# A change to a kernel

A Trainium2 kernel in raw Bass for eight cores. Each change is traced through the code before it is run; then its result is given, and at the end why.

## The inputs

From the reference program:

~~~python
D_MODEL = 2048
BATCH = 1
SEQ = 8192
DEPTH = 2
MEM_LEN = 256
HEAD_DIM = 128
N_MIX_HEADS = D_MODEL // HEAD_DIM
MEM_HEADS = 4
MEM_W = MEM_HEADS * HEAD_DIM
ATTN_GROUPS = ((128, 1), (512, 4), (2048, 16))
ATTN_HEADS = N_MIX_HEADS - MEM_HEADS
HEADS_PER_GROUP = ATTN_HEADS // len(ATTN_GROUPS)
ATTN_W = ATTN_HEADS * HEAD_DIM
ATTN_OUT_W = HEADS_PER_GROUP * HEAD_DIM
BLK = 128
SGU_GROUPS = ATTN_HEADS
SGU_GROUP_DIM = HEAD_DIM
SGU_W = SGU_GROUPS * SGU_GROUP_DIM
SGU_CHUNK = 128
ROT_DIM = HEAD_DIM // 4
ROPE_THETA = 500000.0
FFN_HIDDEN = ((8 * D_MODEL // 3 + 255) // 256) * 256
NORM_EPS = 1e-6
LN_EPS = 1e-5
NEG_INF = -1e30
kernel_name = 'hybrid_dilated_attn_gmlp_memory_trunk'
def setup_inputs(seed: int = 0) -> dict:
    key = jax.random.key(seed)
    ks = jax.random.split(key, 24)
    n_a = (DEPTH + 1) // 2
    n_b = DEPTH // 2
    def dense(k, shape, fan_in):
        return jax.random.normal(k, shape, jnp.float32) * (fan_in ** -0.5)
    def gain(k, shape):
        return 1.0 + 0.02 * jax.random.normal(k, shape, jnp.float32)
    def small(k, shape):
        return 0.02 * jax.random.normal(k, shape, jnp.float32)
    x = jax.random.normal(ks[0], (BATCH, SEQ, D_MODEL), jnp.float32)
    mem = jax.random.normal(ks[1], (BATCH, MEM_LEN, D_MODEL), jnp.float32)
    offset = jax.random.randint(ks[2], (BATCH, 1), 0, 4096, dtype=jnp.int32)
    positions = offset + jnp.arange(SEQ, dtype=jnp.int32)[None, :]
    return {
        'x': x,
        'mem': mem,
        'positions': positions,
        'mix_norm': gain(ks[3], (DEPTH, D_MODEL)),
        'mem_norm': gain(ks[4], (DEPTH, D_MODEL)),
        'w_mem_kv': dense(ks[5], (DEPTH, D_MODEL, 2 * MEM_W), D_MODEL),
        'ffn_norm': gain(ks[6], (DEPTH, D_MODEL)),
        'w_gate': dense(ks[7], (DEPTH, D_MODEL, FFN_HIDDEN), D_MODEL),
        'w_up': dense(ks[8], (DEPTH, D_MODEL, FFN_HIDDEN), D_MODEL),
        'w_down': dense(ks[9], (DEPTH, FFN_HIDDEN, D_MODEL), FFN_HIDDEN),
        'attn_w_in': dense(ks[10], (n_a, D_MODEL, 3 * ATTN_W + MEM_W), D_MODEL),
        'attn_w_out': dense(ks[11], (n_a, ATTN_OUT_W + MEM_W, D_MODEL), ATTN_OUT_W + MEM_W),
        'sgu_w_in': dense(ks[12], (n_b, D_MODEL, 2 * SGU_W + MEM_W), D_MODEL),
        'sgu_ln_g': gain(ks[13], (n_b, SGU_W)),
        'sgu_ln_b': small(ks[14], (n_b, SGU_W)),
        'sgu_w_spatial': dense(ks[15], (n_b, SGU_GROUPS, SGU_CHUNK, SGU_CHUNK), SGU_CHUNK),
        'sgu_b_spatial': gain(ks[16], (n_b, SGU_GROUPS, SGU_CHUNK)),
        'sgu_w_out': dense(ks[17], (n_b, SGU_W + MEM_W, D_MODEL), SGU_W + MEM_W),
        'final_norm': gain(ks[18], (D_MODEL,)),
    }
~~~

## The kernel

This version passes the check below. Parts that the changes do not touch are left out, as marked.

~~~python
import heapq
import numpy as np
import concourse.bass as bass
import concourse.mybir as mybir
from contextlib import ExitStack
from concourse.bass_utils import run_bass_kernel_spmd
F32 = mybir.dt.float32
BF16 = mybir.dt.bfloat16
F16 = mybir.dt.float16
I32 = mybir.dt.int32
AF = mybir.ActivationFunctionType
ALU = mybir.AluOpType
NCORES = 8
TOK = 1024
DM = 2048
FF = 5632
HALO = 2688
EPS = 1e-6
LN_EPS = 1e-5
KB = 1024
BASE = 16512
ENGS = ("pe", "act", "dve", "pool", "sp")
GR = 32
class Op:
    __slots__ = ("eng", "ins", "wr", "dur", "deps", "raw", "prio", "slot", "cnt", "pos", "start",
                 "end", "cons", "after", "follow", "nd", "lat", "tbl", "waits", "sig", "clk", "ready")
class Prog:
# ... lines 28 to 34 left out
        self.prio = 0.0
# ... lines 36 to 43 left out
    def op(self, eng, ins, rd=(), wr=(), dur=0.3, slot=None, lat=0.12, tbl=None, prio=None, after=()):
        o = Op()
        o.eng, o.dur, o.slot, o.lat, o.tbl = eng, dur, slot, lat, tbl
        o.ins = ins if isinstance(ins, list) else [ins]
        o.wr = wr
        self.prio += 1.0
        o.prio = self.prio if prio is None else prio
# ... lines 51 to 80 left out
        o.after = list(after)
# ... lines 82 to 201 left out
    def build(self):
# ... lines 203 to 212 left out
        with ExitStack() as es:
            sems = {e: es.enter_context(nc.semaphore("s_" + e)) for e in ENGS}
# ... lines 215 to 237 left out
def dvet(n, acc=1):
    return 0.16 + n / acc / 960.0
class Buf:
# ... lines 241 to 253 left out
    def r(self, lo=0, hi=None):
        hi = self.n if hi is None else hi
        return ("S", self.off + lo * self.es, self.off + hi * self.es)
    def r3(self, nb, stride, lo, hi):
        return [("S", self.off + (b * stride + lo) * self.es, self.off + (b * stride + hi) * self.es) for b in range(nb)]
# ... lines 259 to 265 left out
NFF = FF // 128
DGROUPS = [(0, 14), (14, 16), (30, 14)]
# ... lines 268 to 277 left out
def build():
    nc = bass.Bass("TRN2", target_bir_lowering=False)
    P = Prog(nc)
    def din(name, shape, dt=F32):
        return nc.dram_tensor(name, list(shape), dt, kind="ExternalInput").ap()
# ... lines 283 to 290 left out
    gfin_d = din("gfin", [128, DM])
# ... lines 292 to 294 left out
    w1 = din("w1", [14, 128, 4096])
    wo1 = din("wo1", [8, 128, 4096])
    wgu = din("wgu", [88, 128, 4096])
    wd = din("wd", [2, 128, NFF * DM])
    lngb_d = din("lngb", [128, 24])
    bsp_d = din("bsp", [128, 1536])
    wst_d = din("wst", [128, 1536])
    y = nc.dram_tensor("y", [TOK, DM], F32, kind="ExternalOutput").ap()
# ... lines 303 to 308 stand in the diff
    arenas = [(nc.alloc_sbuf_tensor_at(f"units{i}", [128, n], F16, offset=BASE + lo), lo)
              for i, (lo, n) in enumerate(((0, 24 * KB), (112 * KB, 46 * KB + 384)))]
    def unit_arena(off):
        return arenas[off >= 112 * KB]
    xs = sb("xs", 48 * KB, 64 * KB, F32)
    hT = sb("hT", 56 * KB, 32 * KB)
    hT16 = sb("hT16", 56 * KB, 32 * KB, F16)
    Vh = sb("Vh", 0, 4 * HALO * 2)
# ... lines 317 to 324 left out
    stg = [sb(f"stg{i}", o_ * KB, 16 * KB) for i, o_ in enumerate((160, 144, 88))]
# ... lines 326 to 330 left out
    tcm = sb("tcm", 100 * KB, 4 * KB, F32)
    attnT = sb("attnT", 156 * KB, 16 * KB)
    SA = [[sb(f"SA{i}_{c}", o_ * KB, 4 * KB, F16) for c, o_ in enumerate(oo)] for i, oo in enumerate(((0, 4), (32, 36), (96, 104)))]
    TA = {a_: sb(f"TA{a_}", a_ * KB, 8 * KB, F16) for a_ in (128, 136, 144)}
    snA = [sb(f"snA{i}", int(o_ * KB), 2 * KB, F32) for i, o_ in enumerate((201.5, 8, 40, 88, 90))]
    rot = [sb(f"rot{i}", (176 + 2 * i) * KB, 2 * KB, F32) for i in range(2)]
    rta = sb("rta", 180 * KB, 2 * KB, F32)
    rbf = [sb(f"rbf{i}", (42 + i) * KB, KB) for i in range(2)]
    cjunk = sb("cjunk", 203 * KB + 512, 512, F32)
    hTq = sb("hTq", 0, 32 * KB, F16)
    Sq = [sb(f"Sq{i}", (128 + 8 * i) * KB, 8 * KB, F16) for i in range(3)]
    fring = [sb(f"fr{i}", o_ * KB, 8 * KB, F16) for i, o_ in enumerate((112, 184, 120, 192))]
    fT = [sb(f"ft{i}", o_ * KB, 8 * KB, F16) for i, o_ in enumerate((152, 160))]
    fst = [sb(f"fs{i}", 40 * KB + 2048 * i, 2048, F16) for i in range(4)]
# ... lines 345 to 350 stand in the diff
    Btab = sb("Btab", 32 * KB, 6 * KB, F32)
    wsT = sb("wsT", 200 * KB, 3 * KB, F16)
    onesh = sb("onesh", 188 * KB, 256, F16)
    tV = [sb(f"tV{i}", o_ * KB, 4 * KB, F16) for i, o_ in enumerate((200, 184, 188))]
    tU = sb("tU", 40 * KB, 8 * KB, F16)
    snv = sb("snv", 152 * KB, 32 * KB, F32)
    snapU = [sb(f"snu{i}", (192 + 2 * i) * KB, 2 * KB, F32) for i in range(4)]
    ut = [sb(f"ut{i}", o_ * KB, KB, F16) for i, o_ in enumerate((203, 38, 39))]
    mkt = sb("mkt", 52 * KB, 2 * KB, F16)
    mvt = sb("mvt", 54 * KB, 2 * KB)
    memKTs = [sb("memKT0", 172 * KB, 2048), sb("memKT1", 184 * KB, 2048, F16)]
    memVs = [sb("memV0", 174 * KB, 2048), sb("memV1", 186 * KB, 2048)]
    pts = [[sb(f"pt{l}_{i}", o_ * KB + 1024 * i, 1024) for i in range(3 - l)] for l, o_ in enumerate((182, 188))]
# ... lines 364 to 384 left out
    psall = nc.alloc_psum_tensor("psall", [128, 8, 512], F32)
    def bank(b):
        return psall[:, b, :]
    def bankb(b):
        return psall[:, b, :].bitcast(F16)
    def PB(b):
        return ("P", b)
# ... lines 392 to 396 left out
    vbf_h = nc.alloc_sbuf_tensor_at("validbf", [128, 32], BF16, offset=BASE + small.off + 128)
# ... lines 398 to 401 left out
    def kreg(k):
        return ("K", k)
    stat_i = [0]
    def stat():
        i = stat_i[0] % 96
        stat_i[0] += 1
        return small[STAT0 + i:STAT0 + i + 1], ("K", "st%d" % i)
    def pe(ins, rd, wr, n, cnt=None, **kw):
        c = len(ins) if cnt is None else cnt
# ... lines 411 to 418 stand in the diff
        return P.op("pool", f, rd, wr, mb / 0.33, slot=slot, **kw)
    class Ring:
        order = (112, 120, 128, 136)
        n = 0
        bufs = {}
        gen = {}
        def load(self, src, half=False, at=None):
# ... lines 426 to 428 left out
            key = (at, half)
            if key not in self.bufs:
                self.bufs[key] = sb(f"ring{at}_{int(half)}", at * KB, 8 * KB, F16 if half else BF16)
# ... lines 432 to 441 left out
    def proj(b, n, mms, rd, split=2):
# ... lines 443 to 465 left out
    def rot_tables():
# ... lines 467 to 469 left out
        for which, dst in ((0, tabS), (1, tabC)):
            src = tang
            if which == 1:
                dve(lambda v: v.tensor_scalar(out=tcm.ap, in0=tang.ap, scalar1=float(np.pi / 2), scalar2=None, op0=ALU.add),
                    [tang.r()], [tcm.r()], 1024)
                src = tcm
# ... lines 476 to 493 left out
    def rot_group(rt, rb_, n, ca, sa, treg, outs, defer=0):
        ta, ro = rta.ap[:, 0:n], rt.ap[:, 0:n]
        pr = P.prio + defer if defer else None
        def dve(f, rd, wr, n, acc=1):
            return P.op("dve", f, rd, wr, dvet(n, acc), prio=pr)
# ... lines 499 to 502 left out
        for q, (dst, dreg, view) in enumerate(outs):
            src = view(rb_.ap[32 * q:32 * q + 32, 0:n])
# ... lines 505 to 509 left out
    def norm_T(src_of, n, g0, keep_rs=None, own=None, halo=None, stage=None):
        if stage is not None:
            sid, sg, step, base = stage[0], stage[1], n, 0
        elif own is None:
            sid = (0, 1, 2, 0, 1)[st_i[0]]
            st_i[0] += 1
            sg, step, base = stg[sid], n, 0
        else:
            sid, sg, step, base = 6 + own, hT, TOK, own * n
# ... lines 519 to 528 left out
        def front(after=(), pre=True):
# ... lines 530 to 606 left out
        if key not in held:
# ... lines 608 to 618 left out
        def vunit(tt, part=None):
# ... lines 620 to 662 left out
        st = {}
        q, cc = QUAD[bi]
        for nm, tab, rep in (("C", tabC, repC), ("S", tabS, repS)):
# ... lines 666 to 734 left out
        sr = [q[c].r() for q in SA]
        out, x, y_, op, rd, wr = {
            1: (s3[0], hq3(1, 0), hq3(1, 1), ALU.add, hreg(1, 0) + hreg(1, 1), [sr[0]]),
            2: (s3[1], s3[0], hq3(0, 0), ALU.subtract, [sr[0]] + hreg(0, 0), [sr[1]]),
            3: (hq3(1, 0), hq3(0, 0), hq3(1, 0), ALU.subtract, hreg(0, 0) + hreg(1, 0), hreg(1, 0)),
            4: (s3[2], hq3(0, 1), s3[1], ALU.subtract, hreg(0, 1) + [sr[1]], [sr[2]])}[which]
# ... lines 741 to 743 left out
    def piece0(src, kind, arg):
# ... lines 745 to 747 left out
        T = TA[144 if p == 1 else (128, 136)[p % 2]]
        X, Y = (0, 1) if p % 2 == 0 else (1, 0)
        st = {}
# ... lines 751 to 758 left out
        def prod(b, W, blk, mv, first, last):
            f, rg = mv
            for h in range(2):
                lo = blk * 1024 + h * 512
                pe([(lambda t, k=k: t.matmul(bank(b), W[blk * 1024 + k * 128:blk * 1024 + k * 128 + 128], f(k), start=(first and k == 0),
                                             stop=(last and k == 7), skip_group_check=True)) for k in range(h * 4, h * 4 + 4)],
                   [W.r(lo, lo + 512)] + rg, [PB(b)], 512)
# ... lines 766 to 811 left out
        def f1():
            prod(X, w, 0, hA(0, 0), True, False)
            st["s1"] = snapshot(X)
        def f2():
            prod(Y, w, 3, hA(1, 0), True, True)
            out(0, 0, bank(Y), PB(Y), st["s1"])
        def f3():
            prod(X, T, 2, sA(1), False, False)
            st["s2"] = snapshot(X)
        def f4():
            prod(Y, T, 1, hA(0, 1), True, False)
            st["s7"] = snapshot(Y)
        def f5():
            prod(X, T, 0, sA(0), False, False)
            out(1, 1, bank(X), PB(X), st["s7"])
        def f6():
            prod(Y, T, 3, hA(1, 1), False, True)
            out(0, 1, bank(Y), PB(Y), st["s2"])
        def f7():
            prod(X, w, 2, sA(2), False, True)
            out(1, 0, bank(X), PB(X), None)
            if kind == "qk":
                rt, rb_ = st["rt"]
                outs = [target(c, th, 32) for c in range(2) for th in range(2)]
                rot_group(rt, rb_, 512, tabC[0:512], tabS[0:512], [tabC.r(0, 512), tabS.r(0, 512)], outs, 24 if arg[1] < 2 else 0)
# ... lines 837 to 844 left out
        kind, th, n = XB[bi]
# ... lines 846 to 861 left out
    v_, k_ = halo_units(0, n0[2], n0[3])
    run(v_ + k_)
    n2, no0 = xnorm(2), xnorm(6)
    d2 = n2[0]()
    no0[0](after=d2[3:])
    v_, k_ = halo_units(1, n1[2], n1[3])
    interleave(v_ + k_, no0[1])
    n3, no1 = xnorm(3), xnorm(7)
    d3 = n3[0]()
    no1[0](after=d3[3:])
    v_, k_ = halo_units(2, n2[2], n2[3])
# ... lines 873 to 875 left out
    nm = norm_T(lambda qd: memT_d[:, qd * 1024:(qd + 1) * 1024], 256, 64, keep_rs=rsm, stage=(4, stgm))
    n5 = norm_T(x_src(5), 128, 0, halo=5, stage=(5, stg5))
    v_, k_ = halo_units(3, n3[2], n3[3])
# ... lines 879 to 886 left out
        sl = slice(k * 256, (k + 1) * 256)
# ... lines 888 to 890 left out
    PV, PK, PO = 0, 2 * HALO, 4 * HALO
    G3, G2 = 2048, 2560
    def park_halo(lo, hi):
        for buf, base, o_, nm_ in ((Vh, 0, PV, "v"), (KTh, 2 * HALO, PK, "k")):
# ... lines 895 to 903 left out
        for buf, base, o_, nm_ in ((Vh, VPOS[i] * HALO, PV, "v"), (KTh, i * HALO, PK, "k")):
            spdma(lambda q, buf=buf, base=base, o_=o_: q.dma_start(out=buf[base:base + HALO], in_=park[:, o_ + i * HALO:o_ + (i + 1) * HALO]),
                  [kreg("pk%s%d" % (nm_, lo)) for lo in (0, G3, G2)], [buf.r(base, base + HALO)], f"pl{nm_}{i}", 0.7)
        dst = Vo.ap.rearrange("p (g r) -> p g r", g=3)[:, :, VPOS[i] * 1024:VPOS[i] * 1024 + 1024]
        src = park[:, PO:PO + 6144].rearrange("p (g r) -> p g r", g=3)[:, :, i * 1024:i * 1024 + 1024]
# ... lines 909 to 918 left out
    v_, k_ = halo_units(4, n4[2], n4[3])
# ... lines 920 to 923 left out
    v_, k_ = halo_units(5, n5[2], n5[3])
# ... lines 925 to 930 left out
    for which in (1, 2, 4, 3):
# ... lines 932 to 942 left out
    def mem_attn(layer, m, q_ap, q_reg, dst, dst_regs, late=False):
# ... lines 944 to 972 left out
    def mem0(m, th, late=False):
# ... lines 974 to 1061 left out
        todo = [(0, [g1_item(-1), g1_item(0), g1_item(7)], (masks[0:512], 1, 512))]
# ... lines 1063 to 1078 left out
    def x_load(t, after=()):
# ... lines 1080 to 1136 left out
        lo = ((tok // 512 * 2 + k // 8) * 8 + k % 8) * 512 + tok % 512
        return slice(lo, lo + n)
    def hq_r(k, tok, n):
        sl = hq_(k, tok, n)
# ... lines 1141 to 1143 left out
    def norm_tile(xn, t, g0, early, lo, hi=2048):
# ... lines 1145 to 1160 left out
    def quads(c):
        cs = slice(c * 128, (c + 1) * 128)
        a11, a12, a21, a22 = (quarter(th, hf)[:, :, cs] for th in range(2) for hf in range(2))
        s1, s2, s4 = (S3[i][:, :, cs] for i in range(3))
        def hr(th, hf):
            return [hq_r(hf * 8 + k, th * 512 + cs.start, 128) for k in range(8)]
        def sr(i):
            return [Sq[i].r(k * 512 + cs.start, k * 512 + cs.stop) for k in range(8)]
        def tt(out, x, y_, op, rd, wr):
            dve(lambda v: v.tensor_tensor(out=out, in0=x, in1=y_, op=op), rd, wr, 1024, 2)
# ... lines 1171 to 1202 left out
    sg_i = [0]
    sn_i = [0]
    def hq(hf, th):
        return (lambda k: hTq[hq_(hf * 8 + k, th * 512, 512)],
                [hq_r(hf * 8 + k, th * 512, 512) for k in range(8)])
    def sq_(i):
        return (lambda k: Sq[i][k * 512:(k + 1) * 512], [Sq[i].r()])
    def ffn(layer, tiles_done, half_done):
        bufs = {}
        nl = [0]
        live = {}
        todo_ = []
        done_ = set()
        def pump():
            prog = True
            while prog:
                prog = False
                held_ = []
                for e in list(todo_):
                    key, lo, hi, req, fn = e
                    if all(r in done_ for r in req) and not any(a < hi and lo < b for a, b in live.values()) \
                            and not any(a < hi and lo < b for a, b in held_):
                        todo_.remove(e)
                        live[key] = (lo, hi)
                        done_.add(key)
                        fn()
                        prog = True
                    else:
                        held_.append((lo, hi))
        def want(key, buf, lo, hi, req, fn):
            r = buf.r(lo, hi)
            todo_.append((key, r[1], r[2], req, fn))
        def retire(*keys):
            for k in keys:
# ... lines 1237 to 1243 stand in the diff
                pooldma(lambda g_, rb=rb, src=wgu[layer * NFF + nl[0]]: g_.dma_start(out=rb.ap, in_=src), [], [rb.r()], f"f{rslot(nl[0])}", 2.1)
                nl[0] += 1
        def tsum(p):
            w, T = bufs[p], fT[p % 2]
            dve(lambda v: v.tensor_tensor(out=T[0:2048], in0=w[1024:3072], in1=w[0:2048], op=ALU.subtract),
                [w.r(0, 3072)], [T.r(0, 2048)], 2048, 2)
            dve(lambda v: v.tensor_tensor(out=T[2048:3072], in0=w[2048:3072], in1=T[0:1024], op=ALU.subtract),
                [w.r(2048, 3072), T.r(0, 1024)], [T.r(2048, 3072)], 1024, 2)
            dve(lambda v: v.tensor_tensor(out=T[3072:4096], in0=w[3072:4096], in1=T[2048:3072], op=ALU.subtract),
                [w.r(3072, 4096), T.r(2048, 3072)], [T.r(3072, 4096)], 1024, 2)
        def take(pool, ctr):
            ctr[0] += 1
            return pool[ctr[0] % len(pool)]
        up_i = [0]
        def steps(p):
            w, T = bufs[p], fT[p % 2]
            X, Y, V = {0: (0, 1, 6), 1: (3, 4, 7), 2: (2, 5, 1)}.get(p, ((0, 1, 2), (3, 4, 5))[p % 2])
            sb_ = fst[p % 4]
            def prod(b, W, blk, mv, first, last):
                f, rg = mv
                pe([(lambda t, k=k: t.matmul(bank(b), W[blk * 1024 + k * 128:blk * 1024 + k * 128 + 128], f(k),
                                             start=(first and k == 0), stop=(last and k == 7), skip_group_check=True)) for k in range(8)],
                   [W.r(blk * 1024, blk * 1024 + 1024)] + rg, [PB(b)], 512)
            def snapshot(b):
                s_ = take(snap, sn_i)
                act(lambda a: a.copy(out=s_.ap, in_=bank(b)), [PB(b)], [s_.r()], 512)
                return s_
            def hidden(th, g_src, g_reg, u):
                sg = take(sgb, sg_i)
                act(lambda a: a.activation(out=sg.ap, in_=g_src, func=AF.Silu), [g_reg], [sg.r()], 512, tbl="silu")
                so, sr = sb_[th * 512:th * 512 + 512], sb_.r(th * 512, th * 512 + 512)
                dve(lambda v: v.tensor_tensor(out=so, in0=u.ap, in1=sg.ap, op=ALU.mult), [u.r(), sg.r()], [sr], 512, 2)
            st = {}
            def f1():
                prod(X, w, 0, hq(0, 0), True, False)
                st["s1"] = snapshot(X)
            def f2():
                prod(Y, w, 3, hq(1, 0), True, True)
                u = st["u0"] = take(upb, up_i)
                s1 = st["s1"]
                dve(lambda v: v.tensor_tensor(out=u.ap, in0=bank(Y), in1=s1.ap, op=ALU.add), [PB(Y), s1.r()], [u.r()], 512)
# ... lines 1285 to 1291 left out
            def f3():
                prod(X, T, 2, sq_(1), False, False)
                st["s2"] = snapshot(X)
            def f4():
                prod(V, T, 1, hq(0, 1), True, False)
                st["s7"] = snapshot(V)
            def f5():
                prod(X, T, 0, sq_(0), False, False)
                g1 = snapshot(X)
                s7 = st["s7"]
                dve(lambda v: v.tensor_tensor(out=g1.ap, in0=g1.ap, in1=s7.ap, op=ALU.add), [g1.r(), s7.r()], [g1.r()], 512)
                st["g1"] = g1
            def f6():
                prod(V, T, 3, hq(1, 1), False, True)
                u = take(upb, up_i)
                s2, g1 = st["s2"], st["g1"]
                dve(lambda v: v.tensor_tensor(out=u.ap, in0=bank(V), in1=s2.ap, op=ALU.add), [PB(V), s2.r()], [u.r()], 512)
                hidden(1, g1.ap, g1.r(), u)
            def f7():
                prod(X, w, 2, sq_(2), False, True)
                hidden(0, bank(X), PB(X), st["u0"])
# ... lines 1313 to 1318 stand in the diff
        BS = {(n, k): sb(f"b{layer}_{n}_{k}", o_ * KB, DGROUPS[steps_[n][0]][1] * 512, F16) for n in range(6) for k, o_ in zip(BKEYS, BPLACE[layer][n])}
        def uq(u, G, kh, h):
            return [u.r(k * 256 + h * 128, k * 256 + h * 128 + 128) for k in range(kh * G // 2, (kh + 1) * G // 2)]
        def unit_want(g, tp):
            f0, G = DGROUPS[g]
            u, v_ = U[g, tp]
            n = G * 64
            a = u.ap.rearrange("p (e k h q) -> p e k h q", e=2, h=2, q=128)
            a11, a12, a21, a22 = a[:, 0, :, 0, :], a[:, 1, :, 0, :], a[:, 0, :, 1, :], a[:, 1, :, 1, :]
            s_ = [v_[i * n:(i + 1) * n].rearrange("p (k q) -> p k q", q=128) for i in range(3)]
            sr = [v_.r(i * n, (i + 1) * n) for i in range(3)]
# ... lines 1330 to 1347 stand in the diff
            G = DGROUPS[steps_[n][0]][1]
            w_ = G * 256
            base = DGROUPS[steps_[n][0]][0] * DM + steps_[n][1] * G * 1024
            def load(key):
# ... lines 1352 to 1359 stand in the diff
                for i in range(4):
                    sl = slice(i * c, (i + 1) * c)
                    dve(lambda v, sl=sl: v.tensor_tensor(out=o_[sl], in0=x[sl], in1=y_[sl], op=ALU.subtract),
                        [x.r(sl.start, sl.stop), y_.r(sl.start, sl.stop)], [o_.r(sl.start, sl.stop)], c, 2, prio=P.prio + 8 + 3 * i)
            def t2():
                sum_("B22", "T1", "T2")
                sum_("B22", "B12", "B12")
                done_.add((n, "T3"))
            for k in ("B11", "B12", "B22", "B21"):
                load(k)
            want((n, "T1"), BS[n, "T1"], 0, w_, [(n, "B11"), (n, "B12")], lambda: sum_("B12", "B11", "T1"))
            want((n, "T2"), BS[n, "T2"], 0, w_, [(n, "B22"), (n, "T1")], t2)
            want((n, "T4"), BS[n, "T4"], 0, w_, [(n, "B21"), (n, "T2")], lambda: sum_("B21", "T2", "T4"))
        set_i = [0]
        def dsets(n, tps):
            g, jp = steps_[n]
            G = DGROUPS[g][1]
# ... lines 1377 to 1381 left out
            def A(kh, h):
                return (lambda u, k: u[0][(kh * hG + k) * 256 + h * 128:(kh * hG + k) * 256 + h * 128 + 128], lambda u: uq(u[0], G, kh, h), "U")
            def S(i):
                o_ = i * hG * 128
                return (lambda u, k: u[1][o_ + k * 128:o_ + k * 128 + 128], lambda u: [u[1].r(o_, o_ + hG * 128)], f"U{i + 1}")
            def prod(b, a_, u, key, first, last):
                f, rg, _ = a_
                w = BS[n, key]
                pe([(lambda t, k=k: t.matmul(bank(b), f(u, k), w[k * 512:(k + 1) * 512], start=(first and k == 0), stop=(last and k == hG - 1),
                                             skip_group_check=True)) for k in range(hG)], [w.r()] + rg(u), [PB(b)], 512)
            j1, j2 = 2 * jp, 2 * jp + 1
            for i, (b, a_, key, first, last, dt, j) in enumerate((
# ... lines 1394 to 1397 left out
                for tp in tps:
                    if key == "B12":
                        assert (n, "T3") in done_
                    assert (n, key) in live and (a_[2], g, tp) in live, (n, tp, key, a_[2])
                    prod(banks[tp][b], a_, U[g, tp], key, first, last)
                    add_x(banks[tp][b], 2 * tp + dt, j)
                    if tp == 3:
                        retire((n, key))
                    if jp == 1 and i in (2, 4, 5, 6):
                        retire((("U2", "U1", "U", "U3")[(2, 4, 5, 6).index(i)], g, tp))
        def fits(*bufs_):
            for b in bufs_:
                r = b.r()
# ... lines 1411 to 1420 stand in the diff
                todo = [first[q][i] for q in range(3) for i in range(2)]
                todo += [lambda q=q, c=c: first[q][7](c) for c in range(4) for q in range(2)] + first[0][3:7]
# ... lines 1423 to 1428 stand in the diff
                        live["q", th, hf] = hTq.r((th * 2 + hf) * 4096, (th * 2 + hf + 1) * 4096)[1:]
                for i in range(3):
                    hold(("S", i), Sq[i])
                for i in range(4):
                    hold(("fr", i), fring[i])
                    hold(("fs", i), fst[i])
                for i in range(2):
                    hold(("ft", i), fT[i])
                for k, bl in (("sn", snap), ("up", upb), ("sg", sgb)):
                    for i, b in enumerate(bl):
                        hold((k, i), b)
                for k in range(14):
                    done_.add(("hid", DGROUPS[0][1] - 1))
                step_want(0)
                for tp in range(4):
                    unit_want(0, tp)
            if p == NFF - 2:
                break
# ... lines 1447 to 1453 stand in the diff
        for i, f in enumerate(zip(steps(NFF - 2)[0:7], steps(NFF - 1)[0:7])):
# ... lines 1455 to 1460 stand in the diff
        retire(*[("sn", i) for i in range(6)], *[("up", i) for i in range(4)], *[("sg", i) for i in range(3)])
        for g in range(3):
            done_.add(("hid", sum(DGROUPS[g]) - 1))
        pump()
        for n, (g, jp) in enumerate(steps_):
            if n + 1 < len(steps_):
                step_want(n + 1)
                if jp == 1:
                    for tp in range(4):
                        unit_want(g + 1, tp)
# ... lines 1471 to 1488 left out
        if tp in (1, 2):
# ... lines 1490 to 1505 left out
        for o_, x, y_ in (("T1", "B12", "B11"), ("T2", "B22", "T1"), ("B12", "B22", "B12"), ("T4", "B21", "T2")):
# ... lines 1507 to 1511 left out
        t0, st = ts[0], ts[1] - ts[0]
        ap = G1.ap.rearrange("p (t r) -> p t r", r=2048)[:, t0:t0 + st + 1:st, lo:lo + n]
        return ap, [G1.r(t * 2048 + lo, t * 2048 + lo + n) for t in ts]
    def v_unit(cb, B, pair):
        X, Y = vset[0] % 4, 4 + vset[0] % 2
        V = Y
        vset[0] += 1
        st = {}
        def A(hf, th):
            return (lambda k, t: hTq[hq_(hf * 8 + k, th * 512 + t * 128, 128)],
                    [hq_r(hf * 8 + k, th * 512 + t * 128, 128) for k in range(8) for t in pair])
        def S(i):
            return (lambda k, t: Sq[i][k * 512 + t * 128:k * 512 + t * 128 + 128], [Sq[i].r(k * 512 + t * 128, k * 512 + t * 128 + 128) for k in range(8) for t in pair])
        def prod(b, a_, key, first, last):
            f, rg = a_
            w, _, wr = B[key]
            for i, t in enumerate(pair):
                pe([(lambda e, k=k, i=i, t=t: e.matmul(bank(b)[:, i * 256:(i + 1) * 256], f(k, t), w(k), start=(first and i == 0 and k == 0),
                                             stop=(last and i == 1 and k == 7), skip_group_check=True)) for k in range(8)],
                   wr + rg, [PB(b)], 256)
        def snapshot(b):
# ... lines 1533 to 1535 left out
            rg = [snv.r(t * 1024 + 768, (t + 1) * 1024) for t in (2 * i, 2 * i + 1)]
# ... lines 1537 to 1540 left out
        def fin(dt, c):
            return g_tiles([t + 4 * dt for t in pair], cb * 512 + c * 256, 256)
# ... lines 1543 to 1549 left out
        def add(dst, a_, a_r, s_):
            dve(lambda v: v.tensor_tensor(out=dst[0], in0=a_, in1=s_[0], op=ALU.add), a_r + s_[1], dst[1], 512)
            gelu(dst, dst[0], dst[1])
        def f1():
            prod(X, A(0, 0), "B11", True, False)
            st["s1"] = snapshot(X)
        def f2():
            prod(Y, A(1, 0), "B21", True, True)
            add(fin(0, 0), two(bank(Y)), [PB(Y)], st["s1"])
        def f3():
            prod(X, S(1), "T2", False, False)
            st["s2"] = snapshot(X)
        def f4():
            prod(V, A(0, 1), "B12", True, False)
            st["s7"] = snapshot(V)
        def f5():
            prod(X, S(0), "T1", False, False)
            g1 = snapshot(X)
            add(fin(1, 1), g1[0], g1[1], st["s7"])
        def f6():
            prod(V, A(1, 1), "T4", False, True)
            add(fin(1, 0), two(bank(V)), [PB(V)], st["s2"])
            stats(1)
        def f7():
            prod(X, S(2), "B22", False, True)
            d = fin(0, 1)
            gelu(d, two(bank(X)), [PB(X)])
            stats(0)
# ... lines 1578 to 1583 left out
        B = blocks_v(cb)
# ... lines 1585 to 1621 left out
        ur, hr, rr = kreg("lnu"), kreg("lnh"), kreg("lnr")
# ... lines 1623 to 1643 left out
        T = tU
# ... lines 1645 to 1649 left out
    def piece_u(w, rows, gated):
        T = tU
        o_ = pb_i[0] % 4
        X, Y, V = ((0, 1, 2), (3, 0, 1), (2, 3, 0), (1, 2, 3))[o_]
        pb_i[0] += 1
        st = {}
        def A(hf, th):
            return (lambda k: hTq[hq_(hf * 8 + k, th * 512, 512)], [hq_r(hf * 8 + k, th * 512, 512) for k in range(8)])
        def S(i):
            return (lambda k: Sq[i][k * 512:(k + 1) * 512], [Sq[i].r()])
        def prod(b, W, blk, mv, first, last):
            f, rg = mv
            for h in range(2):
                lo = blk * 1024 + h * 512
                pe([(lambda t, k=k: t.matmul(bank(b), W[blk * 1024 + k * 128:blk * 1024 + k * 128 + 128], f(k), start=(first and k == 0),
                                             stop=(last and k == 7), skip_group_check=True)) for k in range(h * 4, h * 4 + 4)],
                   [W.r(lo, lo + 512)] + rg, [PB(b)], 512)
# ... lines 1667 to 1671 left out
        def out(c, th, src, src_r, s_=None):
# ... lines 1673 to 1695 left out
        g1 = snapshot(X)
# ... lines 1697 to 1703 left out
        dst, dr = g_row(g, th)
# ... lines 1705 to 1710 left out
        for th in range(2):
# ... lines 1712 to 1747 left out
        for hf in range(2):
# ... lines 1749 to 1755 left out
    last = [(t, 2) for t in (0, 4, 1, 5)] + [(0, 3), (4, 3), (2, 2), (1, 3), (3, 2), (5, 3), (6, 2), (7, 2)] + [(t, 3) for t in (2, 3, 6, 7)]
# ... lines 1757 to 1805 left out
    g1 = T0 - 128 + np.arange(128)
# ... lines 1807 to 1830 left out
    rg = lambda a, n: np.arange(a, a + n)
# ... lines 1832 to 1834 left out
    half = 16
# ... lines 1836 to 1853 left out
    pw = []
# ... lines 1855 to 1859 left out
        g_, u_ = np.asarray(inp["w_gate"][l], np.float32), np.asarray(inp["w_up"][l], np.float32)
# ... lines 1861 to 1865 left out
        for f0, G in DGROUPS:
# ... lines 1867 to 1901 left out
        T0 = c * TOK
# ... lines 1903 to 1915 left out
        pr = np.zeros((4, 1024), np.int32)
# ... lines 1917 to 1928 left out
~~~

## The check

Each version is built for the chip and then run in the instruction-level simulator with its race detector on. The run must end, and the outputs must be finite and agree with the reference within bounds. A version can fail by a data race, a semaphore race, a deadlock, NaN or inf, wrong values, a read of memory that it has not written, or a refusal by the build. The simulator fills memory that was never written with NaN and refuses most reads of bytes that still belong to an earlier tile.

## Change 1, to the kernel above

~~~diff
--- before.py
+++ after.py
@@ -303,6 +303,7 @@
     mk1d = nc.dram_tensor("mk1d", [128, 1024], F16).ap()
     mv1d = nc.dram_tensor("mv1d", [128, 1024], BF16).ap()
     hid = nc.dram_tensor("hid", [4, 128, NFF * 256], F16).ap()
+    xpk = nc.dram_tensor("xpk", [128, 4 * DM], F32).ap()
     park = nc.dram_tensor("park", [128, 4 * HALO + 6144], BF16).ap()
     def sb(name, off, nbytes, dt=BF16, arena=None):
         return Buf(nc, name, off, nbytes, dt, arena=arena)
@@ -345,6 +346,13 @@
     snap = [sb(f"snap{i}", 168 * KB + 2048 * i, 2048, F32) for i in range(6)]
     upb = [sb(f"upb{i}", 180 * KB + 1024 * i, 1024, F16) for i in range(4)]
     sgb = [sb(f"sgb{i}", 200 * KB + 1024 * i, 1024, F16) for i in range(3)]
+    frp = [sb(f"frp{i}", o_ * KB, 16 * KB, F16) for i, o_ in enumerate((112, 184))]
+    T0p = [sb(f"t0p{i}", (152 + 4 * i) * KB, 4 * KB, F16) for i in range(2)]
+    T2p, T3p = sb("t2p", 160 * KB, 4 * KB, F16), sb("t3p", 164 * KB, 4 * KB, F16)
+    s1p, u0p = sb("s1p", 168 * KB, 4 * KB, F32), sb("u0p", 180 * KB, 2 * KB, F16)
+    SL = {k: sb("sl" + k, o_ * KB, 8 * KB, F16) for k, o_ in (("a", 80), ("b", 88), ("d", 96))}
+    TL = {k: sb("tl" + k, o_ * KB, 4 * KB, F16) for k, o_ in (("a", 104), ("b", 108), ("d", 32))}
+    snq = {k: sb("snq" + k, o_ * KB, KB, F32) for k, o_ in (("a", 36), ("b", 37), ("d", 38))}
     gfin = sb("gfin", 134 * KB, 8 * KB, F32)
     G1 = sb("G1", 152 * KB, 32 * KB, F16)
     memT1p = sb("memT1p", 164 * KB, 8 * KB)
@@ -411,8 +419,10 @@
         return P.op("pe", ins, rd, wr, c * mmt(n), **kw)
     def act(f, rd, wr, n, tbl=None, **kw):
         return P.op("act", f, rd, wr, actt(n), tbl=tbl, **kw)
+    last_dve = [None]
     def dve(f, rd, wr, n, acc=1, **kw):
-        return P.op("dve", f, rd, wr, dvet(n, acc), **kw)
+        last_dve[0] = P.op("dve", f, rd, wr, dvet(n, acc), **kw)
+        return last_dve[0]
     def spdma(f, rd, wr, slot, mb, **kw):
         return P.op("sp", f, rd, wr, mb / 0.33, slot=slot, **kw)
     def pooldma(f, rd, wr, slot, mb, **kw):
@@ -1237,7 +1247,7 @@
                 del live[k]
             pump()
         def rslot(p):
-            return p % 4 if p < NFF - 3 else (2, 3, 0)[p - NFF + 3]
+            return (0, 2, 1, 3)[p % 4] if p < NFF - 3 else (2, 3, 0)[p - NFF + 3]
         def load_upto(done):
             while nl[0] < NFF and max([q for q in range(nl[0]) if rslot(q) == rslot(nl[0])], default=-1) <= done:
                 rb = bufs[nl[0]] = fring[rslot(nl[0])]
@@ -1313,6 +1323,170 @@
                 spdma(lambda q: q.dma_start(out=hid[:, :, p * 256:(p + 1) * 256].rearrange("t p c -> p t c"),
                                             in_=sb_.ap.rearrange("p (t c) -> p t c", t=4)), [sb_.r()], [kreg(f"hid{p}")], f"h{p % 4}", 0.3)
             return [f1, f2, f3, f4, f5, f6, f7, f3c]
+        HB = {"a": 0, "b": 4096, "d": 8192}
+        WB_ = {"a": 0, "b": 3, "d": 1}
+        def level2_forms(key):
+            blk = hTq[HB[key]:HB[key] + 4096].rearrange("p (k t) -> p k t", t=512)
+            sl = SL[key]
+            s_ = [sl[i * 1024:(i + 1) * 1024].rearrange("p (k t) -> p k t", t=256) for i in range(4)]
+            a11, a12, a21, a22 = (blk[:, kp * 4:kp * 4 + 4, tt_ * 256:tt_ * 256 + 256] for tt_ in range(2) for kp in range(2))
+            def hr(tt_, kp):
+                lo = HB[key] + tt_ * 256
+                return [hTq.r(lo + k * 512, lo + k * 512 + 256) for k in range(kp * 4, kp * 4 + 4)]
+            def sr(i):
+                return [sl.r(i * 1024, (i + 1) * 1024)]
+            for out, x, y_, op, rd, i in ((s_[0], a21, a22, ALU.add, hr(1, 0) + hr(1, 1), 0), (s_[1], s_[0], a11, ALU.subtract, sr(0) + hr(0, 0), 1),
+                                          (s_[3], a11, a21, ALU.subtract, hr(0, 0) + hr(1, 0), 3), (s_[2], a12, s_[1], ALU.subtract, hr(0, 1) + sr(1), 2)):
+                dve(lambda v, out=out, x=x, y_=y_, op=op: v.tensor_tensor(out=out, in0=x, in1=y_, op=op), rd, sr(i), 1024, 2, prio=P.prio + 20)
+        def pw(n):
+            return frp[n % 2]
+        def wblk(n, c, b, lo=0, hi=1024):
+            o_ = c * 4096 + b * 1024
+            return pw(n)[o_ + lo:o_ + hi], pw(n).r(o_ + lo, o_ + hi)
+        def pair_load(n, half):
+            src = wgu[layer * NFF + 2 * n:layer * NFF + 2 * n + 2, :, half * 2048:half * 2048 + 2048].rearrange("c p x -> p c x")
+            dst = pw(n).ap.rearrange("p (c x) -> p c x", c=2)[:, :, half * 2048:half * 2048 + 2048]
+            pooldma(lambda g_: g_.dma_start(out=dst, in_=src), [], pw(n).r3(2, 4096, half * 2048, half * 2048 + 2048), f"fp{half}{n % 2}", 2.1)
+            if half:
+                nl[0] = 2 * n + 2
+                for p in (2 * n, 2 * n + 1):
+                    bufs[p] = fring[rslot(p)]
+        def pair_sum(n, which):
+            v4 = pw(n).ap.rearrange("p (c b x) -> p c b x", c=2, b=4)
+            two_ = lambda b_: b_.ap.rearrange("p (c x) -> p c x", c=2)
+            wr = lambda b: [wblk(n, c, b)[1] for c in range(2)]
+            T0 = T0p[n % 2]
+            out, x, y_, rd, w_ = {0: (two_(T0), v4[:, :, 1], v4[:, :, 0], wr(1) + wr(0), [T0.r()]),
+                                  1: (v4[:, :, 1], v4[:, :, 2], v4[:, :, 1], wr(1) + wr(2), wr(1)),
+                                  2: (two_(T2p), v4[:, :, 2], two_(T0), wr(2) + [T0.r()], [T2p.r()]),
+                                  3: (two_(T3p), v4[:, :, 3], two_(T2p), wr(3) + [T2p.r()], [T3p.r()])}[which]
+            dve(lambda v: v.tensor_tensor(out=out, in0=x, in1=y_, op=ALU.subtract), rd, w_, 2048, 2, prio=P.prio + 14)
+        def level2_sums(n, key):
+            b, T = WB_[key], TL[key]
+            w = pw(n).ap
+            o0, o1 = b * 1024, 4096 + b * 1024
+            x01 = w[:, o1:o1 + 1024].rearrange("p (c x) -> p c x", c=2)
+            y01 = w.rearrange("p (c x) -> p c x", c=2)[:, :, o0:o0 + 512]
+            R_ = lambda c, lo: wblk(n, c, b, lo, lo + 512)[1]
+            pr = P.prio + 14
+            dve(lambda v: v.tensor_tensor(out=T[0:1024].rearrange("p (c x) -> p c x", c=2), in0=x01, in1=y01, op=ALU.subtract),
+                [R_(1, 0), R_(1, 512), R_(0, 0)], [T.r(0, 1024)], 1024, 2, prio=pr)
+            dve(lambda v: v.tensor_tensor(out=T[1024:1536], in0=w[:, o1 + 512:o1 + 1024], in1=T[0:512], op=ALU.subtract),
+                [R_(1, 512), T.r(0, 512)], [T.r(1024, 1536)], 512, 2, prio=pr)
+            dve(lambda v: v.tensor_tensor(out=T[1536:2048], in0=w[:, o0 + 512:o0 + 1024], in1=T[1024:1536], op=ALU.subtract),
+                [R_(0, 512), T.r(1024, 1536)], [T.r(1536, 2048)], 512, 2, prio=pr)
+        def level2(n, key, A, B, fin):
+            b, T, sl, q4 = WB_[key], TL[key], SL[key], snq[key]
+            def h(kp, tt_):
+                lo = HB[key] + kp * 2048 + tt_ * 256
+                return lambda k: hTq[lo + k * 512:lo + k * 512 + 256], [hTq.r(lo + k * 512, lo + k * 512 + 256) for k in range(4)]
+            def S(i):
+                return lambda k: sl[i * 1024 + k * 256:i * 1024 + k * 256 + 256], [sl.r(i * 1024, (i + 1) * 1024)]
+            def W(c, half):
+                ap, rg = wblk(n, c, b, half * 512, half * 512 + 512)
+                return lambda k: ap[:, k * 128:k * 128 + 128], rg
+            def Tt(i):
+                return lambda k: T[i * 512 + k * 128:i * 512 + k * 128 + 128], T.r(i * 512, (i + 1) * 512)
+            def mul(bk, half, w_, h_, start=False):
+                (wf, wr), (hf, hr) = w_, h_
+                pe([(lambda t, k=k: t.matmul(bank(bk)[:, half * 256:half * 256 + 256], wf(k), hf(k), start=(start and k == 0), stop=False,
+                                             skip_group_check=True)) for k in range(4)], [wr] + hr, [PB(bk)], 256)
+            def f1():
+                mul(B, 0, W(0, 0), h(0, 0), True)
+            def f4():
+                mul(B, 1, Tt(1), S(3))
+                act(lambda a: a.copy(out=bank(A)[:, 0:256], in_=bank(B)[:, 0:256]), [PB(B)], [PB(A)], 256)
+                act(lambda a: a.copy(out=q4.ap, in_=bank(B)[:, 256:512]), [PB(B)], [q4.r()], 256)
+            def f2():
+                mul(A, 0, W(0, 1), h(1, 0))
+            def f3():
+                mul(B, 0, Tt(2), S(1))
+                act(lambda a: a.copy(out=bank(A)[:, 256:512], in_=bank(B)[:, 0:256]), [PB(B)], [PB(A)], 256)
+                dve(lambda v: v.tensor_tensor(out=bank(A)[:, 256:512], in0=bank(A)[:, 256:512], in1=q4.ap, op=ALU.add), [PB(A), q4.r()], [PB(A)], 256)
+            def f5():
+                mul(B, 0, Tt(0), S(0))
+                dve(lambda v: v.tensor_tensor(out=bank(B)[:, 256:512], in0=bank(B)[:, 0:256], in1=q4.ap, op=ALU.add), [PB(B), q4.r()], [PB(B)], 256)
+            def f6():
+                mul(A, 1, Tt(3), h(1, 1))
+                fin(0)
+            def f7():
+                mul(B, 0, W(1, 1), S(2))
+                fin(1)
+            return [f1, f2, f3, f4, f5, f6, f7]
+        YB, VB = (2, 3), (4, 5)
+        l2 = {}
+        def pair_steps(n):
+            X = ((0, 1), (6, 7))[n % 2]
+            st = {}
+            def snap_to(b, i):
+                act(lambda a: a.copy(out=snap[i].ap, in_=bank(b)), [PB(b)], [snap[i].r()], 512)
+            def u0(c):
+                if c:
+                    dve(lambda v: v.tensor_tensor(out=u0p.ap.rearrange("p (c t) -> p c t", c=2), in0=psall[:, YB[0]:YB[1] + 1, :],
+                                                  in1=s1p.ap.rearrange("p (c t) -> p c t", c=2), op=ALU.add), [PB(YB[0]), PB(YB[1]), s1p.r()], [u0p.r()], 1024)
+            def prod(b, W, lo, mv):
+                f, rg = mv
+                pe([(lambda t, k=k: t.matmul(bank(b), W[lo + k * 128:lo + k * 128 + 128], f(k), start=False, stop=False, skip_group_check=True)) for k in range(8)],
+                   [W.r(lo, lo + 1024)] + rg, [PB(b)], 512)
+            def gated(c, th, g_src, g_reg, u):
+                sg = take(sgb, sg_i)
+                act(lambda a: a.activation(out=sg.ap, in_=g_src, func=AF.Silu), [g_reg], [sg.r()], 512, tbl="silu")
+                st_ = fst[(2 * n + c) % 4]
+                def fin():
+                    dve(lambda v: v.tensor_tensor(out=st_[th * 512:th * 512 + 512], in0=u.ap, in1=sg.ap, op=ALU.mult), [u.r(), sg.r()],
+                        [st_.r(th * 512, th * 512 + 512)], 512, 2)
+                return fin
+            def f3(c):
+                prod(X[c], T2p, c * 1024, sq_(1))
+                snap_to(X[c], 2 + c)
+            def f5(c):
+                prod(X[c], T0p[n % 2], c * 1024, sq_(0))
+                s7 = snap[4 + c]
+                dve(lambda v: v.tensor_tensor(out=s7.ap, in0=bank(X[c]), in1=s7.ap, op=ALU.add), [PB(X[c]), s7.r()], [s7.r()], 512)
+                st[c] = gated(c, 1, s7.ap, s7.r(), upb[2 + c])
+            def f6(c):
+                prod(VB[c], T3p, c * 1024, hq(1, 1))
+                dve(lambda v: v.tensor_tensor(out=upb[2 + c].ap, in0=bank(VB[c]), in1=snap[2 + c].ap, op=ALU.add), [PB(VB[c]), snap[2 + c].r()], [upb[2 + c].r()], 512)
+                st[c]()
+            def f7(c):
+                p = 2 * n + c
+                prod(X[c], pw(n), c * 4096 + 2048, sq_(2))
+                gated(c, 0, bank(X[c]), PB(X[c]), upb[c])()
+                spdma(lambda q: q.dma_start(out=hid[:, :, p * 256:(p + 1) * 256].rearrange("t p c -> p t c"),
+                                            in_=fst[p % 4].ap.rearrange("p (t c) -> p t c", t=4)), [fst[p % 4].r()], [kreg(f"hid{p}")], f"h{p % 4}", 0.3)
+            l2[n] = {"a": level2(n, "a", X[0], X[1], lambda c: snap_to(X[c], c)), "b": level2(n, "b", YB[0], YB[1], u0),
+                     "d": level2(n, "d", VB[0], VB[1], lambda c: snap_to(VB[c], 4 + c))}
+            return [lambda f=f, c=c: f(c) for f in (f3, f5, f6, f7) for c in range(2)]
+        def subs(n, names):
+            for nm in names.split():
+                l2[n][nm[0]][int(nm[1]) - 1]()
+        def pair(n, last):
+            plain = plains.pop(n)
+            if not last:
+                pair_sum(n + 1, 0)
+                level2_sums(n + 1, "a")
+                plains[n + 1] = pair_steps(n + 1)
+            for i, f in enumerate(plain):
+                f()
+                subs(n, ("d2 d3 b1 b4", "d5 b2 b3", "d6 b5", "d7 b6", "b7", "", "", "")[i])
+                if i == 3:
+                    pair_load(n + 2, 0)
+                if last:
+                    if i == 5:
+                        tsum(2 * n + 2)
+                    continue
+                subs(n + 1, ("", "", "", "a1 a4", "a2 a3", "a5", "a6", "a7 d1 d4")[i])
+                if i == 1:
+                    pair_sum(n + 1, 1)
+                    pair_sum(n + 1, 2)
+                if i == 3:
+                    level2_sums(n + 1, "d")
+                    level2_sums(n + 1, "b")
+                if i == 5:
+                    pair_sum(n + 1, 3)
+            pair_load(n + 2, 1)
+        plains = {}
+        L2A, L2B = 4, 36
         U = {(g, tp): (sb(f"u{layer}_{g}_{tp}", int(UPLACE[layer][g][tp][0] * KB), DGROUPS[g][1] * 512, F16, unit_arena(UPLACE[layer][g][tp][0] * KB)),
                        sb(f"v{layer}_{g}_{tp}", int(UPLACE[layer][g][tp][1] * KB), DGROUPS[g][1] * 384, F16, unit_arena(UPLACE[layer][g][tp][1] * KB))) for g in range(3) for tp in range(4)}
         steps_ = [(g, jp) for g in range(3) for jp in range(2)]
@@ -1330,18 +1504,18 @@
             r = {(kh, h): uq(u, G, kh, h) for kh in range(2) for h in range(2)}
             def load():
                 spdma(lambda q: q.dma_start(out=u.ap, in_=hid[tp][:, f0 * 256:(f0 + G) * 256]),
-                      [kreg(f"hid{f0 + k}") for k in range(G)], [u.r()], f"u{tp}", G * 0.066, lat=4.0)
-            def tt(out, x, y_, op, rd, wr):
-                dve(lambda v: v.tensor_tensor(out=out, in0=x, in1=y_, op=op), rd, wr, n, 2)
+                      [kreg(f"hid{f0 + k}") for k in range(G)], [u.r(), kreg(f"uin{tp}")], f"u{tp}", G * 0.066, lat=4.0)
+            def tt(out, x, y_, op, rd, wr, **kw):
+                dve(lambda v: v.tensor_tensor(out=out, in0=x, in1=y_, op=op), rd, wr, n, 2, **kw)
             def s1():
-                tt(s_[0], a21, a22, ALU.add, r[0, 1] + r[1, 1], [sr[0]])
+                tt(s_[0], a21, a22, ALU.add, r[0, 1] + r[1, 1], [sr[0]], after=[last_dve[0]] if g == 0 else [])
             def s23():
                 tt(s_[1], s_[0], a11, ALU.subtract, [sr[0]] + r[0, 0], [sr[1]])
                 tt(a21, a11, a21, ALU.subtract, r[0, 0] + r[0, 1], r[0, 1])
             def s4():
                 tt(s_[2], a12, s_[1], ALU.subtract, r[1, 0] + [sr[1]], [sr[2]])
             want(("U", g, tp), u, 0, G * 256, [("hid", f0 + G - 1)], load)
-            want(("U1", g, tp), v_, 0, n, [("U", g, tp)], s1)
+            want(("U1", g, tp), v_, 0, n, [("U", g, tp)] + ([("tail", 5)] if g == 0 else []), s1)
             want(("U2", g, tp), v_, n, 2 * n, [("U1", g, tp)], s23)
             want(("U3", g, tp), v_, 2 * n, 3 * n, [("U2", g, tp)], s4)
         def step_want(n):
@@ -1352,8 +1526,8 @@
                 o_ = base + ("B11", "B21", "B12", "B22").index(key) * w_
                 b_ = BS[n, key]
                 want((n, key), b_, 0, w_, [], lambda: pooldma(lambda q: q.dma_start(out=b_.ap, in_=wd[layer][:, o_:o_ + w_]),
-                                                              [U[0, 3][0].r()] if n == 1 else [], [b_.r()],
-                                                              f"b{key}", G * 0.131))
+                                                              [kreg("uin3")] if n == 1 else [], [b_.r()],
+                                                              f"b{key}", G * 0.147))
             def sum_(x, y_, o_):
                 x, y_, o_ = (BS[n, k] for k in (x, y_, o_))
                 c = G * 64
@@ -1411,10 +1585,21 @@
                 assert not any(a < r[2] and r[1] < e for a, e in live.values())
         def hold(key, buf):
             live[key] = buf.r()[1:]
+        for t in range(4, 8):
+            spdma(lambda q, t=t: q.dma_start(out=xpk[:, (t - 4) * DM:(t - 3) * DM], in_=xs[t * DM:(t + 1) * DM]), [xs.r(t * DM, (t + 1) * DM)],
+                  [kreg("xpk%d" % t)], f"xp{t}", 1.05)
         load_upto(-1)
         tsum(0)
         for p in range(NFF):
-            if p + 1 < NFF and p != 1:
+            if L2A <= p < L2B:
+                if p % 2 == 0:
+                    pair(p // 2, p == L2B - 2)
+                continue
+            if p == L2B:
+                for t in range(4, 8):
+                    spdma(lambda q, t=t: q.dma_start(out=xs[t * DM:(t + 1) * DM], in_=xpk[:, (t - 4) * DM:(t - 3) * DM]), [kreg("xpk%d" % t)],
+                          [xs.r(t * DM, (t + 1) * DM)], f"xs{t}", 1.05)
+            if p + 1 < NFF and p != 1 and p + 1 != L2A:
                 tsum(p + 1)
             if p == 0:
                 first = {q: steps(q) for q in range(3)}
@@ -1423,6 +1608,20 @@
                 todo.append(lambda: tsum(2))
             else:
                 todo = first[p][3 if p == 1 else 2:7] if p < 3 else steps(p)[0:7]
+            if p == 2:
+                for key in "abd":
+                    level2_forms(key)
+            if p == L2A - 1:
+                n = L2A // 2
+                plains[n] = pair_steps(n)
+                pair_sum(n, 0)
+                level2_sums(n, "a")
+                pair_sum(n, 1)
+                level2_sums(n, "d")
+                level2_sums(n, "b")
+                pro = ["", "", "a1 a4", "a2 a3", "a5", "a6", "a7 d1 d4"]
+                todo = [lambda f=f, i=i: (f(), subs(n, pro[i]), pair_sum(n, 2) if i == 4 else None, pair_sum(n, 3) if i == 5 else None)
+                        for i, f in enumerate(todo)]
             if p == NFF - 8:
                 for th in range(2):
                     for hf in range(2):
@@ -1447,7 +1646,7 @@
             for f in todo:
                 f()
             load_upto(p)
-            if p == NFF - 7 or p == NFF - 3:
+            if p == NFF - 6 or p == NFF - 3:
                 retire(("fr", rslot(p)))
             if p >= NFF - 4:
                 retire(("fs", p % 4))
@@ -1455,6 +1654,7 @@
             f[0]()
             f[1]()
             retire((("q", 0, 0), ("q", 0, 1), ("S", 1), ("q", 1, 0), ("S", 0), ("q", 1, 1), ("S", 2))[i])
+            done_.add(("tail", i))
             if i == 5:
                 retire(("ft", 0), ("ft", 1))
         retire(("fr", rslot(NFF - 2)), ("fr", rslot(NFF - 1)), ("fs", (NFF - 2) % 4), ("fs", (NFF - 1) % 4))
~~~

### Trace

1. Hunks in order.
- `xpk`: a DRAM tensor, 128 x 8192 F32.
- New SBUF names: `frp` at 112 and 184 KB, `T0p` at 152 and 156, `T2p` 160, `T3p` 164, `s1p` 168, `u0p` 180, `SL` 80/88/96, `TL` 104/108/32, `snq` 36/37/38.
- `dve` records its last op.
- `rslot` permutes the ring slots to (0, 2, 1, 3).
- The large hunk adds a second Winograd level for pairs of hidden chunks, over PSUM banks 0 to 7.
- Unit loads write `uin{tp}`. `s1` gains an `after` and a `("tail", 5)` requirement.
- The B loads of step n == 1 read `uin3`, and all B loads have a new duration.
- xs tiles 4 to 7 are stored to `xpk` and reloaded at p = 36; p = 4..35 run through `pair`.
- p = 2 and p = 3 get a prologue. The slot retire moves to NFF-6, and `done_` gains the tail marks.

2. Do the ring slots agree with the pair buffers? `fring` is 112, 184, 120, 192 KB. p=4 takes slot 0 (112), p=5 slot 2 (120), p=6 slot 1 (184), p=7 slot 3 (192). `frp[0]` is 112..128 and `frp[1]` is 184..200, so c=0 and c=1 land in place. `load_upto(0)` to `load_upto(3)` load p=4..7. At the end 36 to 40 take slots 0, 2, 1, 3, 0, and 41, 42, 43 take 2, 3, 0. Slot 1 is last used by p=38, which is NFF-6, so the moved retire matches.

3. Do the new buffers overwrite anything live? `SL` and `TL` a/b cover 80..112 KB, which is xs tiles 4..7 (xs starts at 48 KB, 8 KB per tile). The stores to `xpk` read `xs.r(...)` and are emitted before `level2_forms`. The reload at p = 36 writes the same ranges and reads `kreg("xpk%d")`. `TL["d"]` and `snq` lie in 32..39 KB, between `hTq` and `fst`. What else is live there is in lines left out.

4. Is the level-two algebra right? `x01` is (W10, W11) and `y01` is (W00, W10), so T0 = W10-W00, T1 = W11-W10, T2 = W11-T0, T3 = W01-T2. Level one has w1-w0, w2-w1, w2-T0, w3-T2, which maps term by term. The forms are s0 = a21+a22, s1 = s0-a11, s3 = a11-a21, s2 = a12-s1. They match the operands of f5, f3, f4 and f7. `HB` b = 4096 is hq(1,0) and d = 8192 is hq(0,1), as `hq_` gives. Block 1 becomes w2-w1 in `pair_sum(...,1)` before `level2_sums(...,"d")` reads it. The algebra holds.

5. Do matmuls with `start=False` on bank A add to the ACT-written seed? The Trainium skill's PSUM page says that ScalarE writes leave the has_written bits alone and that a following matmul adds where the bit is set. For n=2, bank 0 was last started by p=0 at full 512 columns, bank 2 by p=2, and bank 4 by p=3 as Y; for n=3, bank 6 was started by p=0. All of those bits are set. On B, f1 starts the bank on columns 0:256, and f4 then finds 256:512 clear and overwrites. After that all of B's bits are set, so the plain products add. The seed survives.

6. Are the new operands legal? `bank(A)` with `q4`, and `psall[:, YB...]` with `s1p`, each have one PSUM input. The ACT and DVE outputs to PSUM are F32. Nothing is refused here.

7. Does the prologue at p = 3 overwrite tables in use? `pair_sum(n, 2)` at i==4 writes 160..164 KB, blocks 0 and 1 of `fT[1]`. Those were read by f5 (i=4, called first in the lambda) and f4 (i=3). `pair_sum(n, 3)` at i==5 writes blocks 2 and 3 after f6 and f3. Both are in order.

8. Does each pair's plain product see finished level-two results? The plain list is `for f in (f3, f5, f6, f7) for c in range(2)`: i=0 f3(0), 1 f3(1), 2 f5(0), 3 f5(1), 4 f6(0), 5 f6(1), 6 f7(0), 7 f7(1). The loop is `f()` and then `subs(n, ("d2 d3 b1 b4", "d5 b2 b3", "d6 b5", "d7 b6", "b7", ...)[i])`.
- f3 adds onto X, and the "a" product and its snapshots finished in the previous stage ("a7 d1 d4"). Good.
- f7 reads `upb[c]` at i=6,7. `u0` fires in b7 at i=4. Good.
- f6 adds onto VB at i=4,5. d6 and d7 are at i=2,3. Good.
- f5(c) does `s7 = snap[4 + c]` and `in0=bank(X[c]), in1=s7.ap`. The writer of `snap[4]` for this pair is `snap_to(VB[c], 4 + c)`, run as `fin(0)` in d6 and `fin(1)` in d7.

9. Running step 8's last item by hand for n=2: at i=2 f5(0) is emitted and reads `snap[4]`; then d6 writes `snap[4]` from bank 4. At i=3 f5(1) reads `snap[5]`; then d7 writes it from bank 5. Could anything earlier have written the d result there? The prologue emits only "a1 a4 a2 a3 a5 a6 a7 d1 d4". d4 writes banks 4 and 5 and `q4`, not `snap`. So f5(0) gets what the p <= 3 `take(snap, sn_i)` snapshots left.

10. A middle trip, n=10: `snap[4]` was last written by pair 9's d6, after pair 9's own f5(0). The steps between touch snap 0..3 and `snap[5]` only. f5(0) of pair 10 thus adds pair 9's V product. In n=17 it adds pair 16's. Could priority repair this? `snap_to` and this DVE add use default priorities, which rise with emission. The d6 write of `snap[4]` is a later write of bytes that f5 reads, an ordinary write-after-read. If dependencies follow emission order, as the rest of this code needs, the old data is read on every schedule. The tracking lines themselves are left out.

11. What does it spoil? `gated(c, 1, s7.ap, ...)` applies Silu to the gate of tokens 512..1023 in chunks 4..35, that is 32 of 44 hidden chunks, in both layers. The added term is an unrelated product of the same magnitude as the right one, so the gate is wrong at order one. All six snaps were written by the 16 snapshots of p = 0..3, so nothing uninitialised is read and the values stay finite. The accesses carry regions, so no race comes with it.

12. Remaining places. `pair_load(n + 2, 0)` at i==3 overwrites blocks 0 and 1 of `pw(n)`: d7 is emitted before it, and T0p, T2p, T3p are already built. `pair_load(n + 2, 1)` follows f7 and b7. `tsum(36)` at i==5 of n=17 writes 152..160 KB after both f5 calls, and its weights came with `pair_load(18, 0)` and `pair_load(18, 1)`. `("tail", 5)` is added in the tail loop before `pump()`. No cycle shows in the printed lines.

13. Weighing: slots, algebra, written bits and operand rules close. The order of f5 against d6 and d7 does not: each pair's gate takes the preceding contents of `snap[4 + c]`. This is met on every schedule and gives finite, wrong output. The forecast is a failed comparison with the reference. The residual doubt lies in the left-out scheduler and dependency lines.

Verdict before the run: it gives wrong values (chance of passing: 5 in 100).

### Result

The version read memory that it had not written, or went out of bounds.

~~~text
RuntimeError: Attempt to read data for sbuf tensor frp0_117 (id: 80) accessed memory that's potentially conflicting with
  - fr0_94 (line 246, 
~~~

## Trying a fix

The message says that a read through `frp0` (id 80) touched bytes held under `fr0`; line 246 belongs to `fr0`, and the text is cut there. `load_upto` fills p = 4 and 5 through `fring[0]` and `fring[2]`; at p = 3 `pair_sum` and `level2_sums` read those bytes through `frp[0]`. Equal addresses do not make one tensor. The added `frp` line set this off. One owner must serve both names: all lie in 112..200 KB, inside `units1`, so `arena=` supplies it for both directions, `tsum(36)` included. The same slip stands twice more: `u0` reads `s1p` after writes to `snap[0]`, `snap[1]`, and `f7` reads `upb[c]` after a write to `u0p`. Separately, steps 8 to 10 hold: `f5` needs d6 and d7 first.

~~~diff
--- before.py
+++ after.py
@@ -341,5 +341,5 @@
     hTq = sb("hTq", 0, 32 * KB, F16)
     Sq = [sb(f"Sq{i}", (128 + 8 * i) * KB, 8 * KB, F16) for i in range(3)]
-    fring = [sb(f"fr{i}", o_ * KB, 8 * KB, F16) for i, o_ in enumerate((112, 184, 120, 192))]
+    fring = [sb(f"fr{i}", o_ * KB, 8 * KB, F16, unit_arena(o_ * KB)) for i, o_ in enumerate((112, 184, 120, 192))]
     fT = [sb(f"ft{i}", o_ * KB, 8 * KB, F16) for i, o_ in enumerate((152, 160))]
     fst = [sb(f"fs{i}", 40 * KB + 2048 * i, 2048, F16) for i in range(4)]
@@ -347,5 +347,5 @@
     upb = [sb(f"upb{i}", 180 * KB + 1024 * i, 1024, F16) for i in range(4)]
     sgb = [sb(f"sgb{i}", 200 * KB + 1024 * i, 1024, F16) for i in range(3)]
-    frp = [sb(f"frp{i}", o_ * KB, 16 * KB, F16) for i, o_ in enumerate((112, 184))]
+    frp = [sb(f"frp{i}", o_ * KB, 16 * KB, F16, unit_arena(o_ * KB)) for i, o_ in enumerate((112, 184))]
     T0p = [sb(f"t0p{i}", (152 + 4 * i) * KB, 4 * KB, F16) for i in range(2)]
     T2p, T3p = sb("t2p", 160 * KB, 4 * KB, F16), sb("t3p", 164 * KB, 4 * KB, F16)
@@ -1434,5 +1434,5 @@
                 st_ = fst[(2 * n + c) % 4]
                 def fin():
-                    dve(lambda v: v.tensor_tensor(out=st_[th * 512:th * 512 + 512], in0=u.ap, in1=sg.ap, op=ALU.mult), [u.r(), sg.r()],
+                    dve(lambda v: v.tensor_tensor(out=st_[th * 512:th * 512 + 512], in0=u[0], in1=sg.ap, op=ALU.mult), [u[1], sg.r()],
                         [st_.r(th * 512, th * 512 + 512)], 512, 2)
                 return fin
@@ -1444,5 +1444,5 @@
                 s7 = snap[4 + c]
                 dve(lambda v: v.tensor_tensor(out=s7.ap, in0=bank(X[c]), in1=s7.ap, op=ALU.add), [PB(X[c]), s7.r()], [s7.r()], 512)
-                st[c] = gated(c, 1, s7.ap, s7.r(), upb[2 + c])
+                st[c] = gated(c, 1, s7.ap, s7.r(), (upb[2 + c].ap, upb[2 + c].r()))
             def f6(c):
                 prod(VB[c], T3p, c * 1024, hq(1, 1))
@@ -1452,8 +1452,10 @@
                 p = 2 * n + c
                 prod(X[c], pw(n), c * 4096 + 2048, sq_(2))
-                gated(c, 0, bank(X[c]), PB(X[c]), upb[c])()
+                gated(c, 0, bank(X[c]), PB(X[c]), (u0p[c * 512:c * 512 + 512], u0p.r(c * 512, c * 512 + 512)))()
                 spdma(lambda q: q.dma_start(out=hid[:, :, p * 256:(p + 1) * 256].rearrange("t p c -> p t c"),
                                             in_=fst[p % 4].ap.rearrange("p (t c) -> p t c", t=4)), [fst[p % 4].r()], [kreg(f"hid{p}")], f"h{p % 4}", 0.3)
-            l2[n] = {"a": level2(n, "a", X[0], X[1], lambda c: snap_to(X[c], c)), "b": level2(n, "b", YB[0], YB[1], u0),
+            def s1_to(c):
+                act(lambda a: a.copy(out=s1p[c * 512:c * 512 + 512], in_=bank(X[c])), [PB(X[c])], [s1p.r(c * 512, c * 512 + 512)], 512)
+            l2[n] = {"a": level2(n, "a", X[0], X[1], s1_to), "b": level2(n, "b", YB[0], YB[1], u0),
                      "d": level2(n, "d", VB[0], VB[1], lambda c: snap_to(VB[c], 4 + c))}
             return [lambda f=f, c=c: f(c) for f in (f3, f5, f6, f7) for c in range(2)]
@@ -1468,6 +1470,6 @@
                 plains[n + 1] = pair_steps(n + 1)
             for i, f in enumerate(plain):
+                subs(n, ("d2 d3 b1 b4", "d5 b2 b3", "d6 b5", "d7 b6", "b7", "", "", "")[i])
                 f()
-                subs(n, ("d2 d3 b1 b4", "d5 b2 b3", "d6 b5", "d7 b6", "b7", "", "", "")[i])
                 if i == 3:
                     pair_load(n + 2, 0)
~~~

Ring and pair views now share `units1`, and `s1p` and `u0p` are written and read under their own names, so no printed read crosses owners. With `subs(n, ...)` ahead of `f()`, d6 and d7 fill `snap[4]` and `snap[5]` before `f5` reads them; `f6` still follows. No space is added. Risks are the left-out `Buf` code, anything left out that lives in 32..39 KB, the scheduler's handling of the new order, and numeric bounds under a second Winograd level. Chance of passing: 66 in 100.

The patched version passed the check.

The pass confirms that shared owners for the ring and pair views, with `s1p` and `u0p` each written and read under its own name, satisfy the ownership check. By their offsets the arenas leave bytes and order as they were, though the lines of `Buf` that place a view in an arena are left out; moving `subs(n, ...)` before `f()` does change the results, since `f5` now reads the pair's own snapshots. Neither part was run alone, and no chip run was made. The swap reorders i = 0, 1 and 4 too, though only 2 and 3 need it; splitting off the add in `f5` was another place.

## Why change 1 failed

The deciding rule is the checker's, stated under "The check" and shown by the message: bytes are read under the tensor that wrote them. In the passing kernel the printed reads of the ring used the `fring` name that loaded it. By the code a chip would read the bytes just loaded, and the regions in `r` go by address, so this naming fault harms no chip.

The order of `f5` is another matter. A dependency kept by address and emission makes a reader wait for writers emitted before it; it cannot supply a value whose writer is emitted later. By the code a chip would compute the wrong gate too.

The trace in hindsight. Step 2 is right about slots and addresses but stopped short: it said "so c=0 and c=1 land in place" and never asked under which name the bytes were written. The printed code answers this: `pw(n)` returns `frp[n % 2]`, and `frp` and `fring` come from their own `sb(...)` calls without an arena, whereas the units `U` pass `unit_arena(...)`. Step 11's "nothing uninitialised is read" did not test ownership. Step 12 passed over the reverse crossing at `tsum(36)`. Step 6's "Nothing is refused here" and step 8's "Good" for `upb[c]` missed the other two crossings. Step 13 therefore predicted finite output from a run that the check refuses at a read.

Steps 8 to 10 found the second fault correctly from the emission order. The forecast of wrong values was not tested, because the ownership check stopped the run first, and the patched version mended both faults together.

To carry over. When a change adds a second raw SBUF tensor over bytes that another handle loads, check for each first read that writer and reader are views of one allocation, not only that the addresses match.
